# A change to a kernel

A Trainium2 kernel in raw Bass for eight cores. Each change is traced through the code before it is run; then its result is given, and at the end why.

## The inputs

From the reference program:

~~~python
D_MODEL = 1024
BATCH = 8
SEQ = 4096
DEPTH = 2
DEC_BATCH = 8
DEC_SEQ = 32
PAST_LEN = 4096
CHUNK = 64
N_EVEN = (DEPTH + 1) // 2
N_ODD = DEPTH // 2
POOL_GROUPS = 4
POOL_WINDOWS = (2, 4, 8, 16)
POOL_WIDTH = D_MODEL // 2
POOL_GROUP_DIM = POOL_WIDTH // POOL_GROUPS
POOL_HIST = max(POOL_WINDOWS) - 1
ATT_WIDTH = D_MODEL // 2
ATT_HEADS = 8
ATT_HEAD_DIM = ATT_WIDTH // ATT_HEADS
LEFT_CHUNKS = 8
BAND = LEFT_CHUNKS * CHUNK
REL_CLIP = 128
ML_WIDTH = D_MODEL
ML_HEADS = 4
ML_HEAD_DIM = ML_WIDTH // ML_HEADS
EVEN_IN = 2 * POOL_WIDTH + 4 * ATT_WIDTH
ODD_IN = 5 * ML_WIDTH + 2 * ML_HEADS
RMS_EPS = 1e-6
LN_EPS = 1e-6
def setup_inputs(seed: int = 0) -> dict:
    key = jax.random.key(seed)
    ks = jax.random.split(key, 20)
    nrm = jax.random.normal
    f32 = jnp.float32
    cache_rows = min(BAND, PAST_LEN)
    b_i = 0.1 * nrm(ks[16], (N_ODD, ML_HEADS), f32)
    b_f = jnp.linspace(3.0, 6.0, ML_HEADS, dtype=f32)[None, :] + 0.1 * nrm(ks[17], (N_ODD, ML_HEADS), f32)
    return {
        "x_prompt": nrm(ks[0], (BATCH, SEQ, D_MODEL), f32),
        "x_sample": nrm(ks[1], (DEC_BATCH, DEC_SEQ, D_MODEL), f32),
        "cache_pool": nrm(ks[2], (N_EVEN, DEC_BATCH, POOL_HIST, POOL_WIDTH), f32),
        "cache_k": nrm(ks[3], (N_EVEN, DEC_BATCH, cache_rows, ATT_HEADS, ATT_HEAD_DIM), f32),
        "cache_v": nrm(ks[4], (N_EVEN, DEC_BATCH, cache_rows, ATT_HEADS, ATT_HEAD_DIM), f32),
        "state_C": 0.05 * nrm(ks[5], (N_ODD, DEC_BATCH, ML_HEADS, ML_HEAD_DIM, ML_HEAD_DIM), f32),
        "state_n": 0.5 * jnp.abs(nrm(ks[6], (N_ODD, DEC_BATCH, ML_HEADS, ML_HEAD_DIM), f32)),
        "state_m": nrm(ks[7], (N_ODD, DEC_BATCH, ML_HEADS), f32),
        "norm_pre": 1.0 + 0.05 * nrm(ks[8], (DEPTH, D_MODEL), f32),
        "norm_post": 1.0 + 0.05 * nrm(ks[9], (DEPTH, D_MODEL), f32),
        "w_in_even": nrm(ks[10], (N_EVEN, D_MODEL, EVEN_IN), f32) * D_MODEL ** -0.5,
        "w_pool_mix": nrm(ks[11], (N_EVEN, POOL_GROUPS, POOL_GROUP_DIM, POOL_GROUP_DIM), f32) * POOL_GROUP_DIM ** -0.5,
        "pool_scale": 1.0 + 0.1 * nrm(ks[12], (N_EVEN, POOL_WIDTH), f32),
        "rel_bias": 0.5 * nrm(ks[13], (N_EVEN, ATT_HEADS, 2 * REL_CLIP + 1), f32),
        "w_out_even": nrm(ks[14], (N_EVEN, POOL_WIDTH + ATT_WIDTH, D_MODEL), f32) * (POOL_WIDTH + ATT_WIDTH) ** -0.5,
        "w_in_odd": nrm(ks[15], (N_ODD, D_MODEL, ODD_IN), f32) * D_MODEL ** -0.5,
        "b_gate_odd": jnp.concatenate([b_i, b_f], axis=-1),
        "mlstm_norm": 1.0 + 0.05 * nrm(ks[18], (N_ODD, ML_WIDTH), f32),
        "w_out_odd": nrm(ks[19], (N_ODD, ML_WIDTH, D_MODEL), f32) * ML_WIDTH ** -0.5,
    }
~~~

## The kernel

This version passes the check below. Parts that the changes do not touch are left out, as marked.

~~~python
import numpy as np
from contextlib import ExitStack
import concourse.bass as bass
import concourse.mybir as mybir
from concourse.bass_utils import run_bass_kernel_spmd
F32 = mybir.dt.float32
BF16 = mybir.dt.bfloat16
ALU = mybir.AluOpType
AF = mybir.ActivationFunctionType
AX = mybir.AxisListType
D = 1024
T = 4096
NS = 32
NMT = 8
NCH = 32
POOLW = (2, 4, 8, 16)
EPS = 1e-6
class Sig:
    def __init__(self, nc, stack, name, marks, by=1):
        self.name = name
        self.sem = stack.enter_context(nc.semaphore("s_" + name))
        self.marks = marks
        self.by = by
        self.n = 0
        self.layer = 0
# ... lines 26 to 30 left out
    def tick(self, *key):
        self.n += self.by
        self.marks[self.flat(key)] = self.n
        return self.sem, self.by
    def at(self, *key):
        if "second" not in self.marks:
            return self.sem, 1
        return self.sem, self.marks[self.flat(key)]
    def now(self):
        return self.sem, self.n
# ... lines 41 to 44 left out
    def wait_ge(self, sem, value):
        if self.met.get(sem.name, 0) < value:
            self.met[sem.name] = value
            self.e.wait_ge(sem, value)
class Banks:
    def __init__(self, marks, ring, layer=0):
        self.marks = marks
        self.layer = layer
        self.size = ring
        self.area = {}
        self.before = {}
# ... lines 56 to 58 left out
        self.before[key] = [self.held[a] for a in areas if a in self.held]
        for a in areas:
            self.held[a] = key
        self.area[key] = areas
    def ring(self, key):
# ... lines 64 to 76 stand in the diff
    "a_sq", "a_h", "a_bank", "a_tanh", "a_exp", "a_e4", "a_post", "a_kT", "a_m", "a_C", "a_hc", "a_ctr",
    "v_const", "v_e4", "v_hT", "v_V", "v_gate", "v_pool", "v_mix", "v_PT", "v_nrm", "v_att", "v_y",
    "v_m", "v_wv", "v_S", "v_st", "v_C", "v_out", "v_oT", "v_sg",
# ... lines 80 to 86 stand in the diff
W0_COL = {"u": 0, "q": 512, "k": 1024, "V": 1536, "gp": 2048, "ga": 2560}
GROUPS = (((0, 0, 4),), ((-1, 0, 4),), ((-2, 0, 3), (3, 3, 4)), ((-3, 0, 2), (2, 2, 4)), ((-4, 0, 1), (1, 1, 4)))
# ... lines 89 to 93 left out
def l0_order(banks):
    order = []
# ... lines 96 to 98 left out
    def after(n, *s):
        later.append([n, s])
# ... lines 101 to 106 left out
    def dense(item):
        kind = item[0]
        if kind == "call":
            order.extend(s for s in item[1:] if s[0] != "ld" or s[1] < 4 * NMT)
            return
        banks.ring(item)
        order.append(item)
# ... lines 114 to 121 stand in the diff
        return {"hT": 0.45, "mix": 0.25, "call": 0.0, "pool_p": 0.2}.get(item[0], 1.73)
    def in_proj(m):
        items = []
        for j in range(4):
            items.append(("V", m, j))
            if m == NMT - 1:
                items.append(("kt", m, j))
        for kind in ("k", "u", "q", "gp", "ga"):
            for c in range(3 if kind == "ga" else 4):
# ... lines 131 to 154 stand in the diff
                items.append(("out", g, 1))
# ... lines 156 to 164 stand in the diff
        step("sq", g)
        step("h", g)
        step("ld", g + 2)
    for g in (2, 3):
        step("sq", g)
    pending = []
    for r in range(-1, NMT):
        items = round_items(r)
        groups = groups_of(r) if r >= 0 else []
        total = sum(cost(i) for i in items)
        done = 0.0
        spread = len(groups) if r + 1 < NMT else 8
        for n, (hp, j) in enumerate(groups):
            banks.fill(("S", r, hp, j), "S")
            step("qk", r, hp, j)
# ... lines 180 to 191 stand in the diff
            dense(items.pop(0))
    while pending:
        pv(banks, order, *pending.pop(0))
    for item in round_items(NMT):
        dense(item)
    while later:
        passed()
    sample_order(banks, order)
    return order
def pv(banks, order, m, hp, j):
    if j == 0:
        banks.fill(("nd", m, hp), "nd")
    order.append(("pv", m, hp, j))
    if j == 4:
        order.append(("norm", m, hp))
def sample_order(banks, order):
# ... lines 208 to 213 left out
    banks.ring(("s_cpool",))
    order.append(("s_cpool",))
    for kind in ("u", "q", "k", "gp", "ga"):
# ... lines 217 to 222 stand in the diff
    banks.ring(("s_mix",))
    order.append(("s_mix",))
    for hp in range(4):
        banks.fill(("S", "s", hp, 0), "S")
        banks.fill(("nd", "s", hp), "nd")
        order.append(("s_att", hp))
# ... lines 229 to 235 stand in the diff
def rows_of(c):
    return NS if c == "s" else 128
# ... lines 238 to 241 left out
def l1_order(banks):
    order = []
# ... lines 244 to 250 left out
    def after(n, s):
        later.append([n, s])
    def put(s):
        kind = s[0]
        if kind in ("hT", "kT", "outT", "ctr", "cin"):
            banks.ring(s)
        elif kind in ("q", "gate", "k", "v", "o", "z", "out") and s not in banks.area:
            lead(s)
        elif kind in ("S", "gT"):
# ... lines 260 to 265 left out
        if kind in ("q", "gate", "k", "v", "o", "z", "out"):
# ... lines 267 to 287 left out
    def dense(c):
        r = tile_of(c)
        new = tile_chunks(r)[0] == c
        items = [("gate", r)] if new else []
        items += [("k", c, 0), ("k", c, 1), ("o", c, 0), ("z", c, 0), ("o", c, 1), ("z", c, 1), ("v", c, 0), ("v", c, 1)]
        if new:
            items += [("q", r, fc) for fc in range(8)]
        return items
# ... lines 296 to 376 left out
def build_nc(marks):
    nc = bass.Bass("TRN2", target_bir_lowering=False)
    def din(name, shape):
        return nc.dram_tensor(name, shape, F32, kind="ExternalInput").ap()
    def dout(name, shape):
        return nc.dram_tensor(name, shape, F32, kind="ExternalOutput").ap()
# ... lines 383 to 390 left out
    gpre = din("gpre", [128, 2, 8])
    gpost = din("gpost", [128, 2, D])
# ... lines 393 to 395 left out
    pscale = din("pscale", [128, 4])
# ... lines 397 to 399 left out
    corr = din("corr", [128, 4, 16])
    ident = din("ident", [128, 128])
# ... lines 402 to 420 left out
    x1d = nc.dram_tensor("x1d", [T, D], F32, kind="Internal").ap()
    x1sd = nc.dram_tensor("x1sd", [NS, D], F32, kind="Internal").ap()
    with ExitStack() as st:
        S = {n: Sig(nc, st, n, marks) for n in SIGNALS}
# ... lines 425 to 432 left out
        with ExitStack() as st0:
            def sb0(name, shape, dt=F32):
                return st0.enter_context(nc.sbuf_tensor(name, shape, dt))
# ... lines 436 to 438 left out
            E4 = sb0("E4", [128, 8, 4, 128], BF16)
            kR = sb0("kR", [128, 4, 12, 128], BF16)
            Vr = sb0("Vr", [128, 12, 512], BF16)
            qT = sb0("qT", [128, 2, 4, 512], BF16)
            xr = sb0("xr", [128, 2, D])
            h = sb0("h", [128, 2, D], BF16)
            hT = sb0("hT", [128, 8, 512], BF16)
            uT = sb0("uT", [128, 4, 528])
            gpT = sb0("gpT", [128, 4, 512], BF16)
            gaT = sb0("gaT", [128, 4, 512], BF16)
            pooledT = sb0("pooledT", [128, 4, 512], BF16)
            tA = sb0("tA", [128, 2, 528])
            tB = sb0("tB", [128, 2, 528])
            mixedT = sb0("mixedT", [128, 9, 512], BF16)
            ex = sb0("ex", [128, 3, 2, 512], BF16)
            tg = sb0("tg", [128, 2, 512])
            rr = sb0("rr", [128, 512])
            ysb = sb0("ysb", [128, D])
            xq = sb0("xq", [128, 2, D])
            junk = sb0("junk", [128, D], BF16)
            identf = sb0("identf", [128, 128])
            identb = sb0("identb", [128, 128], BF16)
            gpre_t = sb0("gpre_t", [128, 2, 8])
            gpost_t = sb0("gpost_t", [128, D])
            wmixb = sb0("wmixb", [128, 4, 128], BF16)
            pscale_t = sb0("pscale_t", [128, 4])
            corr_t = sb0("corr_t", [128, 4, 16])
            twos = sb0("twos", [128, 64], BF16)
            nhalf = sb0("nhalf", [128, 1])
            nb = sb0("nb", [128, 8, 2])
# ... lines 469 to 471 left out
            prs = sb0("prs", [128, 2, 2])
            ostg = tA[:, :, 0:512]
            biasf = xq[:].rearrange("p a (h d q) -> p (a h) d q", d=2, q=128)
            maskf = ysb[:, 0:256].rearrange("p (d q) -> p d q", d=2)
            hTs = tg[:, 0, 0:128].bitcast(BF16).rearrange("p (k t) -> p k t", k=8)
            uTs = tg[:, 0, 128:320].rearrange("p (g t) -> p g t", g=4)
            qTs = tg[:, 0, 320:384].bitcast(BF16).rearrange("p (g t) -> p g t", g=4)
            kTs = tg[:, 0, 384:448].bitcast(BF16).rearrange("p (g t) -> p g t", g=4)
            tgs = tg[:, 1, 0:256].rearrange("p (k g t) -> p k g t", k=2, g=4)
# ... lines 481 to 488 left out
            B = Banks(marks, 4)
            order = l0_order(B)
            gs_all = [(m, hp, j) for m in range(NMT) for hp, j in groups_of(m)]
            ex_slot = {k: n % 3 for n, k in enumerate(gs_all)}
            ex_prev = {k: gs_all[n - 3] if n >= 3 else None for n, k in enumerate(gs_all)}
            def bank(key):
                return pD[:, B.area[key][0], :]
            def att_chunk(m, hp):
                return 4 + hp if hp or m % 2 == 0 else 8
            def w_of(kind):
                return S["d_w" + {"kt": "k", "ut": "u"}.get(kind, kind)].at(0)
            def pe0(e):
                q = Seq(e)
                def need_free(key):
                    for sv in B.free(key, S):
# ... lines 504 to 529 left out
                for s in order:
# ... lines 531 to 587 left out
                    elif kind == "out" and s[1] != "s":
                        g, hf = s[1:]
# ... lines 590 to 654 left out
            def act0(e):
                q = Seq(e)
                def from_bank(key, out, src):
                    q.wait_ge(*S["pe_bank"].at(key))
                    e.copy(out=out, in_=src).then_inc(*S["a_bank"].tick(key))
                    B.emptied(key, S["a_bank"], *key)
                def square_out(key, nt, par):
                    q.wait_ge(*S["pe_out"].at(key))
                    q.wait_ge(*S["a_sq"].now())
# ... lines 664 to 675 stand in the diff
                        q.wait_ge(*S["a_sq"].now())
                        q.wait_ge(*S["a_post"].now())
                        e.activation(out=junk[:], in_=xr[:, g % 2, :], func=AF.Square, scale=1.0 / 32.0, accum_out=ms[:, g:g + 1]).then_inc(*S["a_sq"].tick(g))
                    elif kind == "h":
                        g = s[1]
                        q.wait_ge(*S["g_rs"].at(g))
                        if g >= 2:
                            q.wait_ge(*S["pe_hT"].at("hT", g - 2))
# ... lines 684 to 742 left out
                    elif kind == "kTc":
                        q.wait_ge(*S["pe_hT"].at(s))
                        src = bank(s).bitcast(BF16).rearrange("p (k t) -> p k t", k=8)[:, 0:4, :]
# ... lines 746 to 749 left out
                    elif kind == "s_feat":
                        src = bank(s)[:, 0:4 * NS].rearrange("p (c t) -> p c t", c=4)
# ... lines 752 to 764 left out
                    elif kind == "s_att":
# ... lines 766 to 770 left out
                        e.activation(out=ex[0:NS, hp % 2, :, 4 * NS:5 * NS], in_=pS[0:NS, :, 4 * NS:5 * NS], func=AF.Exp,
                                     scale=0.125).then_inc(*S["a_exp"].tick("s", hp))
# ... lines 773 to 778 left out
            def tanh_before(s, n):
                return tanhs[tanh_at[s] - n] if tanh_at[s] >= n else None
# ... lines 781 to 787 stand in the diff
                        q.wait_ge(*S["pe_bank"].at("mix", NMT - 1, 3))
                    elif m:
                        q.wait_ge(*S["pe_bank"].at("mix", m - 1, 3))
                    if m == NMT - 1:
                        q.wait_ge(*S["d_o0"].at("v", 3))
                        q.wait_ge(*S["d_o1"].at("k", 3))
# ... lines 794 to 821 stand in the diff
                    q.wait_ge(*S["v_nrm"].now())
                    e.tensor_tensor(out=r, in0=r, in1=gate, op=ALU.mult).then_inc(*S["v_nrm"].tick("rg", m, hp))
                    q.wait_ge(*S["v_nrm"].now())
                    if m == "s" and hp == 0:
                        q.wait_ge(*S["pe_out"].at("out", 4 * NMT - 1, 1))
                    elif m != "s" and m:
# ... lines 828 to 853 stand in the diff
                    if s[0] == "gp":
                        if m:
                            q.wait_ge(*S["v_mix"].at(m - 1, 3))
                        out = gpT[:, c, :]
                    else:
                        if m:
                            q.wait_ge(*S["v_nrm"].at("rg", m - 1, c))
                        out = gaT[:, c, :]
                    e.scalar_tensor_tensor(out=out, in0=tg[:, tanh_slot(s), :], scalar=1.0, in1=bank(s), op0=ALU.add,
                                           op1=ALU.mult).then_inc(*S["v_gate"].tick(s))
                    B.emptied(s, S["v_gate"], *s)
                def hT_out(key, out, nt, *ev):
                    q.wait_ge(*S["pe_hT"].at(key))
                    src = bank(key).bitcast(BF16).rearrange("p (k t) -> p k t", k=8)[:, :, 0:nt]
                    e.tensor_tensor(out=out, in0=src, in1=gpre_t[:, 0, :].unsqueeze(2).to_broadcast([128, 8, nt]), op=ALU.mult).then_inc(*S["v_hT"].tick(*ev))
                    B.emptied(key, S["v_hT"], *ev)
# ... lines 870 to 877 stand in the diff
                        q.wait_ge(*S["v_e4"].now())
                    if kind == "hT":
                        g = s[1]
                        hT_out(s, hT[:, :, (g % 4) * 128:(g % 4 + 1) * 128], 128, g)
                    elif kind == "V":
# ... lines 883 to 886 left out
                        e.tensor_copy(out=Vr[:, (4 * m + j) % 12, :], in_=bank(s)).then_inc(*S["v_V"].tick(s))
                        if m < NMT - 1:
# ... lines 889 to 896 stand in the diff
                        q.wait_ge(*S["pe_bank"].at(key))
                        q.wait_ge(*S["v_gate"].at("gp", m, 3))
                        if m:
                            q.wait_ge(*S["pe_out"].at("out", 4 * m - 1, 1))
                        e.scalar_tensor_tensor(out=mixedT[:, g, :], in0=bank(key), scalar=pscale_t[:, g:g + 1], in1=gpT[:, g, :], op0=ALU.mult,
                                               op1=ALU.mult).then_inc(*S["v_mix"].tick(m, g))
                        B.emptied(key, S["v_mix"], m, g)
                    elif kind == "qk":
# ... lines 905 to 911 left out
                        else:
                            i0, i1, d0 = TABLED[j]
                            lo = max(i0, parts(m, j)[0][1])
                            x = ex[:, b, :, lo * 128:i1 * 128].rearrange("p h (i t) -> p h i t", t=128)
                            t = E4[:, h0:h0 + 2, d0 + lo - i0:d0 + i1 - i0, :]
                        e.tensor_tensor(out=x, in0=x, in1=t, op=ALU.mult).then_inc(*S["v_PT"].tick(s[1:]))
                    elif kind == "norm":
# ... lines 919 to 926 stand in the diff
                        q.wait_ge(*S["a_tanh"].at(s))
                        src = bank(s)[:, 0:4 * NS].rearrange("p (c t) -> p c t", c=4)
                        e.scalar_tensor_tensor(out=(gpT if s[1] == "gp" else gaT)[:, :, 0:NS], in0=tgs[:, 0 if s[1] == "gp" else 1, :, :], scalar=1.0, in1=src,
                                               op0=ALU.add, op1=ALU.mult).then_inc(*S["v_gate"].tick(s))
                        B.emptied(s, S["v_gate"], *s)
                    elif kind == "s_tok" and s[1] == "V":
                        q.wait_ge(*S["pe_bank"].at(s))
# ... lines 934 to 940 stand in the diff
                        q.wait_ge(*S["pe_out"].at("out", 4 * NMT - 1, 1))
                        for g in range(4):
                            i = e.scalar_tensor_tensor(out=mixedT[:, g, 0:NS], in0=bank(s)[:, g * NS:(g + 1) * NS], scalar=pscale_t[:, g:g + 1],
# ... lines 944 to 958 left out
            def pool0(e):
                q = Seq(e)
                def sums(m, ut, n):
# ... lines 962 to 964 left out
                    for g in (2, 3):
                        w = POOLW[g]
                        last = ut[:, g, :]
                        base, lo, k, i = 16 - (w - 1), -(w - 1), 1, 0
# ... lines 969 to 972 left out
                        while k < w:
                            lo = lo + k
                            cnt = n - lo
                            hi = base + k
# ... lines 977 to 979 left out
                            last, base, k, i = tB[:, i % 2, :], 0, 2 * k, i + 1
                def rstd(g, nt, col):
                    q.wait_ge(*S["a_sq"].at(g))
                    e.tensor_scalar(out=ms[0:nt, col:col + 1], in0=ms[0:nt, col:col + 1], scalar1=EPS, scalar2=None, op0=ALU.add).then_inc(*S["g_rs"].tick("eps", g))
                    q.wait_ge(*S["g_rs"].now())
                    e.tensor_tensor(out=rs[0:nt, col:col + 1], in0=ms[0:nt, col:col + 1], in1=nhalf[0:nt, :], op=ALU.pow).then_inc(*S["g_rs"].tick(g))
                def post(g, nt, par):
                    q.wait_ge(*S["a_post"].at("out", g, 1))
                    q.wait_ge(*S["g_prs"].now())
                    e.tensor_tensor(out=prs[0:nt, par, 0:1], in0=pms[0:nt, par, 0:1], in1=pms[0:nt, par, 1:2], op=ALU.add).then_inc(*S["g_prs"].tick("sum", g))
                    q.wait_ge(*S["g_prs"].now())
# ... lines 991 to 998 stand in the diff
                e.memset(nhalf[:], -0.5).then_inc(*S["g_set"].tick("nhalf"))
                for kind in ("V", "k", "u", "q", "gp", "ga"):
                    co = W0_COL[kind]
                    e.dma_start(out=W0[:, :, co:co + 512], in_=w0in[:, :, co:co + 512]).then_inc(*S["d_w" + kind].tick(0))
                    if kind == "V":
                        e.memset(uT[:, :, 0:16], 0.0).then_inc(*S["g_set"].tick("uT"))
                        e.memset(twos[:], 2.0).then_inc(*S["g_set"].tick("twos"))
                e.dma_start(out=W0[:, :, 3072:4096], in_=w0out).then_inc(*S["d_wout"].tick(0))
                e.dma_start(out=wmixb[:], in_=wmix).then_inc(*S["d_wmix"].tick(0))
                for s in order:
                    if s[0] == "sq":
                        rstd(s[1], 128, s[1])
                    elif s[0] == "pool":
                        sums(s[1], uT, 512)
                    elif s[0] == "hist":
                        m = s[1]
# ... lines 1015 to 1025 stand in the diff
                        q.wait_ge(*S["pe_pv"].at(NMT - 2, 3, 4))
                        e.dma_start(out=Vr[:, 8:12, :], in_=cv.rearrange("(b p) f -> p b f", p=128)).then_inc(*S["d_cv"].tick(0))
# ... lines 1028 to 1036 stand in the diff
                started = False
                for s in order:
                    kind = s[0]
                    if kind == "ld":
                        g = s[1]
                        if g >= 2:
                            q.wait_ge(*S["a_h"].at(g - 2))
# ... lines 1044 to 1053 stand in the diff
                            e.dma_start(out=biasf[:, 4 * p:4 * p + 4, :, :], in_=biasT[:, 4 * p:4 * p + 4, 0:2, :]).then_inc(*S["d_bias"].tick(p))
                    elif kind == "V" and s[1] == NMT - 1:
                        j = s[2]
                        q.wait_ge(*S["a_bank"].at(s))
                        e.dma_start(out=o_v_p[j * 128:(j + 1) * 128, :], in_=ostg[:, 0, :]).then_inc(*S["d_o0"].tick("v", j))
                    elif kind == "kt":
                        j = s[2]
                        q.wait_ge(*S["a_bank"].at(s))
                        e.dma_start(out=o_k_p[j * 128:(j + 1) * 128, :], in_=ostg[:, 1, :]).then_inc(*S["d_o1"].tick("k", j))
                    elif kind == "pool_p":
                        q.wait_ge(*S["a_bank"].at(s))
                        e.dma_start(out=o_pool_p, in_=ostg[0:15, 0, :]).then_inc(*S["d_o0"].tick("pool_p"))
                    elif kind == "xq":
                        g = s[1]
                        if g >= 2:
                            q.wait_ge(*S["d_y%d" % (g % 2)].at(g - 2))
# ... lines 1070 to 1076 stand in the diff
                    elif kind == "s_x":
                        e.dma_start(out=xr[0:NS, 0, :], in_=xs).then_inc(*S["d_x0"].tick("s"))
                        q.wait_ge(*S["d_y0"].at(4 * NMT - 2))
                        q.wait_ge(*S["d_y1"].at(4 * NMT - 1))
                        e.dma_start(out=biasS_sb, in_=biasS.rearrange("p h d q -> p (h d q)")).then_inc(*S["d_bias"].tick("s"))
                        q.wait_ge(*S["d_o0"].at("pool_p"))
                        e.dma_start(out=ostg[0:15, 0, :], in_=cpool).then_inc(*S["d_o0"].tick("cpool"))
                    elif kind == "s_tok":
                        which = s[1]
                        q.wait_ge(*S["a_bank"].at(s))
                        if which == "ut":
                            e.dma_start(out=o_pool_s, in_=ostg[17:32, 0, :]).then_inc(*S["d_o0"].tick("pool_s"))
                        elif which == "kt":
# ... lines 1090 to 1096 stand in the diff
            with nc.Block() as block:
# ... lines 1098 to 1103 left out
        with ExitStack() as st1:
# ... lines 1105 to 1110 left out
            xr = sb1("xr1", [128, 2, D])
            h = sb1("h1", [128, 2, D], BF16)
            hT = sb1("hT1", [128, 8, 512], BF16)
# ... lines 1114 to 1126 left out
            xq = sb1("xq1", [128, 2, D])
            ysb = sb1("ysb1", [128, D])
            junk = sb1("junk1", [128, D], BF16)
            gpost_t = sb1("gpost1_t", [128, D])
            identf = sb1("identf1", [128, 128])
            identb = sb1("identb1", [128, 128], BF16)
            tri_t = sb1("tri_t", [128, 128])
            gpre_t = sb1("gpre1_t", [128, 2, 8])
# ... lines 1135 to 1149 left out
            prs = sb1("prs1", [128, 2, 2])
# ... lines 1151 to 1430 left out
                e.tensor_copy(out=identb[:], in_=identf[:]).then_inc(*S["v_const"].tick("identb1"))
                q.wait_ge(*S["d_c1"].at("consts"))
                e.tensor_scalar(out=bgc[0:4, :], in0=bgc[0:4, :], scalar1=-1.0, scalar2=None, op0=ALU.mult).then_inc(*S["v_const"].tick("nbf"))
                e.tensor_scalar(out=gml_t[:], in0=gml_t[:], scalar1=0.25, scalar2=None, op0=ALU.mult).then_inc(*S["v_const"].tick("gml"))
# ... lines 1435 to 1647 left out
                        e.tensor_tensor(out=a, in0=pms[0:nt, sl2(c), 0:1], in1=pms[0:nt, sl2(c), 1:2], op=ALU.add).then_inc(*S["g_prs"].tick("sum1", c))
                        q.wait_ge(*S["g_prs"].now())
                        e.tensor_scalar(out=a, in0=a, scalar1=EPS, scalar2=None, op0=ALU.add).then_inc(*S["g_prs"].tick("eps1", c))
                        q.wait_ge(*S["g_prs"].now())
                        e.tensor_tensor(out=b, in0=a, in1=nhalf[0:nt, :], op=ALU.pow).then_inc(*S["g_prs"].tick("l1", c))
# ... lines 1653 to 1655 left out
                        e.tensor_tensor(out=x, in0=ysb[0:nt, :], in1=x, op=ALU.add).then_inc(*S["g_res"].tick("l1", c))
# ... lines 1657 to 1735 left out
    corr = np.ones((128, 4, 16), np.float32)
# ... lines 1737 to 1748 left out
        marks = {}
# ... lines 1750 to 1753 left out
    biasT, mask5, biasS, corr = _host_consts(f(rel_bias))
# ... lines 1755 to 1782 left out
    pool_p = gather("pool_p", (15, 512))[None]
# ... lines 1784 to 1789 left out
~~~

## The check

Each version is built for the chip and then run in the instruction-level simulator with its race detector on. The run must end, and the outputs must be finite and agree with the reference within bounds. A version can fail by a data race, a semaphore race, a deadlock, NaN or inf, wrong values, a read of memory that it has not written, or a refusal by the build. The simulator fills memory that was never written with NaN and refuses most reads of bytes that still belong to an earlier tile.

## Change 1, to the kernel above

~~~diff
--- before.py
+++ after.py
@@ -64,13 +64,12 @@
         self.fill(key, self.n % self.size)
         self.n += 1
     def emptied(self, key, sig, *event):
-        self.marks[("emptied", self.layer, key)] = (sig.name,) + event
+        self.marks.setdefault(("emptied", self.layer, key), {})[sig.name] = event
     def free(self, key, sigs):
         out = []
         for k in self.before[key]:
-            ev = self.marks.get(("emptied", self.layer, k))
-            if ev is not None:
-                out.append(sigs[ev[0]].at(*ev[1:]))
+            for name, event in self.marks.get(("emptied", self.layer, k), {}).items():
+                out.append(sigs[name].at(*event))
         return out
 SIGNALS = (
     "pe_hT", "pe_bank", "pe_S", "pe_pv", "pe_out", "pe_kT", "pe_ro", "pe_upd", "pe_outT",
@@ -80,7 +79,7 @@
     "g_set", "g_rs", "g_sum", "g_u", "g_res", "g_prs", "g_ln", "g_zero",
 )
 LOADS = (
-    "d_const", "d_x0", "d_x1", "d_xq0", "d_xq1", "d_y0", "d_y1", "d_o0", "d_o1", "d_bias", "d_mask", "d_small", "d_wmix",
+    "d_ident", "d_gpre", "d_const", "d_x0", "d_x1", "d_xq0", "d_xq1", "d_y0", "d_y1", "d_o0", "d_o1", "d_bias", "d_mask", "d_small", "d_wmix",
     "d_wV", "d_wk", "d_wu", "d_wq", "d_wgp", "d_wga", "d_wout", "d_ck", "d_cv", "d_x1s",
     "d_c1", "d_x10", "d_x11", "d_ctr0", "d_ctr1", "d_n", "d_w1g", "d_w1k", "d_w1o", "d_w1z", "d_w1v", "d_w1q", "d_w1out",
 )
@@ -114,8 +113,10 @@
         passed()
         if kind in ("gp", "ga"):
             after(1, "gate", *item)
-        elif kind == "out" and item[2] == 1:
-            after(1, "post", item[1])
+        elif kind == "out":
+            after(1, "y", *item[1:])
+            if item[2] == 1:
+                after(1, "rms", item[1])
         elif kind == "mix":
             after(1, "mixed", item[1], item[2])
     def cost(item):
@@ -131,24 +132,36 @@
                 items.append((kind, m, c))
             if kind == "u":
                 items.append(("call", ("pool", m)))
-                items.append(("pool_p", m, 0) if m == NMT - 1 else ("call", ("hist", m)))
+                if m == NMT - 1:
+                    items.append(("pool_p", m, 0))
         if m + 1 < NMT:
             g = 4 * (m + 1)
             for at, what in ((4, (("sq", g),)), (6, (("sq", g + 1),)), (9, (("h", g), ("ld", g + 2))), (12, (("h", g + 1), ("ld", g + 3))),
                              (17, (("sq", g + 2),)), (20, (("sq", g + 3),))):
                 items.insert(at, ("call",) + what)
         return items
+    def spread_pool(m, items):
+        at = items.index(("call", ("pool", m))) + 1
+        for g in range(4):
+            at += 1
+            items.insert(at, ("call", ("pooled", m, g)) + ((("hist", m),) if g == 3 and m < NMT - 1 else ()))
+            at += 1
     def round_items(r):
         items = []
+        new = in_proj(r + 1) if r + 1 < NMT else []
+        if new:
+            spread_pool(r + 1, new)
+        g0 = 4 * (r + 1)
+        if new:
+            n = 4 if r + 1 == NMT - 1 else 2
+            first, new = new[:n], new[n:]
+            items.extend([("hT", g0), ("call", ("h", g0 + 2), ("ld", g0 + 4)), ("hT", g0 + 1), ("call", ("h", g0 + 3), ("ld", g0 + 5))])
+            items.extend(first)
+            items.extend([("hT", g0 + 2), ("hT", g0 + 3)])
         if 0 <= r < NMT:
             items.append(("ga", r, 3))
-        for j in range(4):
-            if r + 1 < NMT:
-                g = 4 * (r + 1) + j
-                items.append(("hT", g))
-                if j < 2:
-                    items.append(("call", ("h", g + 2), ("ld", g + 4)))
-            if r >= 1:
+        if r >= 1:
+            for j in range(4):
                 g = 4 * (r - 1) + j
                 items.append(("call", ("xq", g)))
                 items.append(("out", g, 0))
@@ -156,9 +169,7 @@
         if 0 <= r < NMT:
             for g in range(4):
                 items.append(("mix", r, g))
-        if r + 1 < NMT:
-            items.extend(in_proj(r + 1))
-        return items
+        return items + new
     for g in (0, 1):
         step("ld", g)
     for g in (0, 1):
@@ -180,12 +191,10 @@
             if n == 0:
                 done += cost(items[0])
                 dense(items.pop(0))
-                if pending:
-                    pv(banks, order, *pending.pop(0))
             while items and done < total * (n + 1) / spread - 0.2:
                 done += cost(items[0])
                 dense(items.pop(0))
-            if pending:
+            if len(pending) == 2:
                 pv(banks, order, *pending.pop(0))
             pending.append((r, hp, j))
         while items:
@@ -217,6 +226,8 @@
         banks.ring(("s_feat", kind))
         order.append(("s_feat", kind))
     order.append(("s_pool",))
+    for g in range(4):
+        order.append(("s_pooled", g))
     for kind in ("ut", "kt", "V"):
         banks.ring(("s_tok", kind))
         order.append(("s_tok", kind))
@@ -229,7 +240,8 @@
     for hf in range(2):
         banks.ring(("out", "s", hf))
         order.append(("out", "s", hf))
-    order.append(("post", "s"))
+        order.append(("y", "s", hf))
+    order.append(("rms", "s"))
 CHUNKS = ["s"] + list(range(NCH))
 def tile_of(c):
     return "s" if c == "s" else c // 4
@@ -664,12 +676,15 @@
                     q.wait_ge(*S["a_post"].now())
                     e.activation(out=junk[0:nt, 0:512], in_=bank(key)[0:nt, :], func=AF.Square, scale=1.0 / 32.0,
                                  accum_out=pms[0:nt, par, key[2]:key[2] + 1]).then_inc(*S["a_post"].tick(key))
-                q.wait_ge(*S["v_e4"].at("nb"))
-                for hh in range(8):
-                    q.wait_ge(*S["d_bias"].at(1))
-                    e.activation(out=E4[:, hh, 1:3, :], in_=biasf[:, hh, :, :], func=AF.Exp, bias=nb[:, hh, 0:1], scale=1.0).then_inc(*S["a_e4"].tick(hh))
+                e4_done = False
                 for s in order:
                     kind = s[0]
+                    if kind == "gp" and not e4_done:
+                        e4_done = True
+                        q.wait_ge(*S["v_e4"].at("nb"))
+                        q.wait_ge(*S["d_bias"].at(1))
+                        for hh in range(8):
+                            e.activation(out=E4[:, hh, 1:3, :], in_=biasf[:, hh, :, :], func=AF.Exp, bias=nb[:, hh, 0:1], scale=1.0).then_inc(*S["a_e4"].tick(hh))
                     if kind == "sq":
                         g = s[1]
                         q.wait_ge(*S["d_x%d" % (g % 2)].at(g))
@@ -781,7 +796,7 @@
             biasS_sb = xq[:].rearrange("p a f -> p (a f)")[:, 0:1280]
             def dve0(e):
                 q = Seq(e)
-                def pool(m, ut, n, first):
+                def pool(m):
                     q.wait_ge(*(S["a_bank"].at("u", m, 3) if m != "s" else S["a_bank"].at("s_feat", "u")))
                     if m == "s":
                         q.wait_ge(*S["a_bank"].at("s_cpool"))
@@ -794,28 +809,28 @@
                     elif m == "s":
                         q.wait_ge(*S["d_o0"].at("pool_p"))
                         q.wait_ge(*S["pe_bank"].at("s_cpool"))
-                    for g, w in enumerate(POOLW):
-                        last = ut[:, g, :]
-                        if g < 2:
-                            base, lo, k, i = 16 - (w - 1), -(w - 1), 1, 0
-                            while k < w:
-                                lo = lo + k
-                                cnt = n - lo
-                                hi = base + k
-                                q.wait_ge(*S["v_pool"].now())
-                                e.tensor_tensor(out=tA[:, i % 2, 0:cnt], in0=last[:, hi:hi + cnt], in1=last[:, hi - k:hi - k + cnt],
-                                                op=ALU.add).then_inc(*S["v_pool"].tick("sum", m, g, i))
-                                last, base, k, i = tA[:, i % 2, :], 0, 2 * k, i + 1
+                def pooled(m, g, ut, n, first):
+                    w = POOLW[g]
+                    last = ut[:, g, :]
+                    if g < 2:
+                        base, lo, k, i = 16 - (w - 1), -(w - 1), 1, 0
+                        while k < w:
+                            lo = lo + k
+                            cnt = n - lo
+                            hi = base + k
                             q.wait_ge(*S["v_pool"].now())
-                        else:
-                            q.wait_ge(*S["g_sum"].at(m, g))
-                            last = tB[:, 0 if g == 2 else 1, :]
-                        if first:
-                            q.wait_ge(*S["d_const"].at(5))
-                            e.tensor_tensor(out=last[:, 0:16], in0=last[:, 0:16], in1=corr_t[:, g, :], op=ALU.mult).then_inc(*S["v_pool"].tick("corr", m, g))
-                            q.wait_ge(*S["v_pool"].now())
-                        e.scalar_tensor_tensor(out=pooledT[:, g, 0:n], in0=last[:, 0:n], scalar=1.0 / w, in1=ut[:, g, 16:16 + n], op0=ALU.mult,
-                                               op1=ALU.subtract).then_inc(*S["v_pool"].tick(m, g))
+                            e.tensor_tensor(out=tA[:, i % 2, 0:cnt], in0=last[:, hi:hi + cnt], in1=last[:, hi - k:hi - k + cnt],
+                                            op=ALU.add).then_inc(*S["v_pool"].tick("sum", m, g, i))
+                            last, base, k, i = tA[:, i % 2, :], 0, 2 * k, i + 1
+                        q.wait_ge(*S["v_pool"].now())
+                    else:
+                        q.wait_ge(*S["g_sum"].at(m, g))
+                        last = tB[:, 0 if g == 2 else 1, :]
+                    if first:
+                        e.tensor_tensor(out=last[:, 0:16], in0=last[:, 0:16], in1=corr_t[:, g, :], op=ALU.mult).then_inc(*S["v_pool"].tick("corr", m, g))
+                        q.wait_ge(*S["v_pool"].now())
+                    e.scalar_tensor_tensor(out=pooledT[:, g, 0:n], in0=last[:, 0:n], scalar=1.0 / w, in1=ut[:, g, 16:16 + n], op0=ALU.mult,
+                                           op1=ALU.subtract).then_inc(*S["v_pool"].tick(m, g))
                 def norm(m, hp, n, r, gate, out, key):
                     q.wait_ge(*S["pe_pv"].at(*key))
                     e.reciprocal(out=r, in_=pDn[:, 0:n]).then_inc(*S["v_nrm"].tick("rc", m, hp))
@@ -828,26 +843,27 @@
                         q.wait_ge(*S["pe_out"].at("out", 4 * m - 1, 1) if hp else S["pe_out"].at("out", 4 * m - 5, 1) if m >= 2 else S["v_nrm"].now())
                     e.tensor_tensor(out=out, in0=pN[:, 0:n], in1=r, op=ALU.mult).then_inc(*S["v_att"].tick(m, hp))
                     B.emptied(("nd", m, hp), S["v_att"], m, hp)
-                def post(g, nt, par):
-                    q.wait_ge(*S["g_prs"].at(g))
+                def y(g, hf, nt):
+                    key = ("out", g, hf)
+                    q.wait_ge(*S["a_post"].at(key))
                     if g == "s":
                         q.wait_ge(*S["g_res"].at(4 * NMT - 1))
                     elif g:
                         q.wait_ge(*S["g_res"].at(g - 1))
-                    for hf in range(2):
-                        key = ("out", g, hf)
-                        e.scalar_tensor_tensor(out=ysb[0:nt, hf * 512:(hf + 1) * 512], in0=bank(key)[0:nt, :], scalar=prs[0:nt, par, 1:2],
-                                               in1=gpost_t[0:nt, hf * 512:(hf + 1) * 512], op0=ALU.mult, op1=ALU.mult).then_inc(*S["v_y"].tick(g, hf))
-                        B.emptied(key, S["v_y"], g, hf)
-                q.wait_ge(*S["d_const"].at(0))
+                    e.tensor_tensor(out=ysb[0:nt, hf * 512:(hf + 1) * 512], in0=bank(key)[0:nt, :], in1=gpost_t[0:nt, hf * 512:(hf + 1) * 512],
+                                    op=ALU.mult).then_inc(*S["v_y"].tick(g, hf))
+                    B.emptied(key, S["v_y"], g, hf)
+                q.wait_ge(*S["d_ident"].at(0))
                 e.tensor_copy(out=identb[:], in_=identf[:]).then_inc(*S["v_const"].tick("identb"))
-                q.wait_ge(*S["d_small"].at(0))
-                e.tensor_scalar(out=nb[:], in0=nb[:], scalar1=-1.0, scalar2=None, op0=ALU.mult).then_inc(*S["v_e4"].tick("nb"))
-                q.wait_ge(*S["d_const"].at(5))
-                e.tensor_scalar(out=pscale_t[:], in0=pscale_t[:], scalar1=0.5, scalar2=None, op0=ALU.mult).then_inc(*S["v_const"].tick("pscale"))
-                q.wait_ge(*S["d_mask"].at(0))
-                for d in (0, 3):
-                    e.tensor_copy(out=E4[:, :, d, :], in_=maskf[:, 1, :].unsqueeze(1).to_broadcast([128, 8, 128])).then_inc(*S["v_e4"].tick("mask", d))
+                q.wait_ge(*S["d_gpre"].at(0))
+                def tables():
+                    q.wait_ge(*S["d_const"].at("all"))
+                    e.tensor_scalar(out=pscale_t[:], in0=pscale_t[:], scalar1=0.5, scalar2=None, op0=ALU.mult).then_inc(*S["v_const"].tick("pscale"))
+                    q.wait_ge(*S["d_small"].at(0))
+                    e.tensor_scalar(out=nb[:], in0=nb[:], scalar1=-1.0, scalar2=None, op0=ALU.mult).then_inc(*S["v_e4"].tick("nb"))
+                    q.wait_ge(*S["d_mask"].at(0))
+                    for d in (0, 3):
+                        e.tensor_copy(out=E4[:, :, d, :], in_=maskf[:, 1, :].unsqueeze(1).to_broadcast([128, 8, 128])).then_inc(*S["v_e4"].tick("mask", d))
                 def gate(s):
                     m, c = s[1:]
                     q.wait_ge(*S["a_tanh"].at(s))
@@ -870,8 +886,11 @@
                 e4_done = False
                 for s in order:
                     kind = s[0]
-                    if kind == "qk" and not e4_done:
+                    if s == ("pooled", 0, 0):
+                        tables()
+                    elif kind == "qk" and not e4_done:
                         e4_done = True
+                        q.wait_ge(*S["v_const"].now())
                         q.wait_ge(*S["a_e4"].at(7))
                         e.tensor_tensor(out=E4[:, :, 1, :], in0=E4[:, :, 1, :], in1=maskf[:, 0, :].unsqueeze(1).to_broadcast([128, 8, 128]),
                                         op=ALU.mult).then_inc(*S["v_e4"].tick("d0"))
@@ -889,8 +908,10 @@
                             B.emptied(s, S["v_V"], *s)
                     elif kind == "gate":
                         gate(s[1:])
-                    elif kind == "pool":
-                        pool(s[1], uT, 512, s[1] == 0)
+                    elif kind == "pooled":
+                        if s[2] == 0:
+                            pool(s[1])
+                        pooled(s[1], s[2], uT, 512, s[1] == 0)
                     elif kind == "mixed":
                         m, g = s[1:]
                         key = ("mix", m, g)
@@ -919,8 +940,8 @@
                         m, hp = s[1:]
                         q.wait_ge(*S["v_gate"].at("ga", m, hp))
                         norm(m, hp, 512, rr[:, :], gaT[:, hp, :], mixedT[:, att_chunk(m, hp), :], (m, hp, 4))
-                    elif kind == "post":
-                        post(s[1], 128 if s[1] != "s" else NS, s[1] % 2 if s[1] != "s" else 0)
+                    elif kind == "y":
+                        y(s[1], s[2], 128 if s[1] != "s" else NS)
                     elif kind == "s_hT":
                         hT_out(s, hTs[:, :, :], NS, "s")
                     elif kind == "s_feat" and s[1] in ("gp", "ga"):
@@ -934,7 +955,9 @@
                         q.wait_ge(*S["v_pool"].now())
                         e.tensor_copy(out=Vs, in_=bank(s)[0:NS, :]).then_inc(*S["v_V"].tick("s"))
                     elif kind == "s_pool":
-                        pool("s", uTs, NS, False)
+                        pool("s")
+                    elif kind == "s_pooled":
+                        pooled("s", s[1], uTs, NS, False)
                     elif kind == "s_mix":
                         q.wait_ge(*S["pe_bank"].at(s))
                         q.wait_ge(*S["v_gate"].at("s_feat", "gp"))
@@ -991,8 +1014,11 @@
                     e.tensor_scalar(out=prs[0:nt, par, 0:1], in0=prs[0:nt, par, 0:1], scalar1=EPS, scalar2=None, op0=ALU.add).then_inc(*S["g_prs"].tick("eps", g))
                     q.wait_ge(*S["g_prs"].now())
                     e.tensor_tensor(out=prs[0:nt, par, 1:2], in0=prs[0:nt, par, 0:1], in1=nhalf[0:nt, :], op=ALU.pow).then_inc(*S["g_prs"].tick(g))
-                def residual(g, nt, x):
+                def residual(g, nt, par, x):
                     q.wait_ge(*S["v_y"].at(g, 1))
+                    q.wait_ge(*S["g_prs"].now())
+                    e.tensor_scalar(out=ysb[0:nt, :], in0=ysb[0:nt, :], scalar1=prs[0:nt, par, 1:2], scalar2=None, op0=ALU.mult).then_inc(*S["g_res"].tick("scale", g))
+                    q.wait_ge(*S["g_res"].now())
                     e.tensor_tensor(out=x, in0=ysb[0:nt, :], in1=x, op=ALU.add).then_inc(*S["g_res"].tick(g))
                 def load_w(name, dst, cols):
                     e.dma_start(out=W0[:, :, cols], in_=dst).then_inc(*S[name].tick(0))
@@ -1015,11 +1041,11 @@
                         q.wait_ge(*S["v_pool"].at(m, 3))
                         q.wait_ge(*S["g_sum"].now())
                         e.tensor_copy(out=uT[:, :, 1:16], in_=uT[:, :, 513:528]).then_inc(*S["g_u"].tick(m))
-                    elif s[0] == "post" and s[1] != "s":
+                    elif s[0] == "rms" and s[1] != "s":
                         g = s[1]
                         post(g, 128, g % 2)
                         q.wait_ge(*S["d_xq%d" % (g % 2)].at(g))
-                        residual(g, 128, xq[:, g % 2, :])
+                        residual(g, 128, g % 2, xq[:, g % 2, :])
                     elif s[0] == "s_x":
                         q.wait_ge(*S["a_h"].at(4 * NMT - 1))
                         e.dma_start(out=ckb, in_=ck.rearrange("(b p) f -> p b f", p=128)).then_inc(*S["d_ck"].tick(0))
@@ -1028,9 +1054,9 @@
                         rstd("s", NS, 32)
                     elif s[0] == "s_pool":
                         sums("s", uTs, NS)
-                    elif s[0] == "post":
+                    elif s[0] == "rms":
                         post("s", NS, 0)
-                        residual("s", NS, xr[0:NS, 0, :])
+                        residual("s", NS, 0, xr[0:NS, 0, :])
                 fence(q, 0)
             def sp0(e):
                 q = Seq(e)
@@ -1044,10 +1070,10 @@
                         e.dma_start(out=xr[:, g % 2, :], in_=xp[g * 128:(g + 1) * 128, :]).then_inc(*S["d_x%d" % (g % 2)].tick(g))
                     if kind == "sq" and not started:
                         started = True
-                        e.dma_start(out=identf[:], in_=ident).then_inc(*S["d_const"].tick(0))
-                        for n, (dst, src) in enumerate(((gpre_t[:], gpre), (gpost_t[:], gpost[:, 0, :]), (pscale_t[:], pscale), (corr_t[:], corr))):
-                            q.wait_ge(*S["d_const"].now())
-                            e.dma_start(out=dst, in_=src).then_inc(*S["d_const"].tick(n + 2))
+                        e.dma_start(out=identf[:], in_=ident).then_inc(*S["d_ident"].tick(0))
+                        e.dma_start(out=gpre_t[:], in_=gpre).then_inc(*S["d_gpre"].tick(0))
+                        for dst, src in ((pscale_t[:], pscale), (corr_t[:], corr), (gpost_t[:], gpost[:, 0, :])):
+                            e.dma_start(out=dst, in_=src).then_inc(*S["d_const"].tick("all"))
                         e.dma_start(out=nb[:], in_=biasT[:, :, 2, 0:2]).then_inc(*S["d_small"].tick(0))
                         e.dma_start(out=maskf, in_=mask5[:, 0:5:4, :]).then_inc(*S["d_mask"].tick(0))
                         for p in range(2):
@@ -1070,7 +1096,7 @@
                         else:
                             q.wait_ge(*S["a_e4"].at(7))
                         e.dma_start(out=xq[:, g % 2, :], in_=xp[g * 128:(g + 1) * 128, :]).then_inc(*S["d_xq%d" % (g % 2)].tick(g))
-                    elif kind == "post" and s[1] != "s":
+                    elif kind == "rms" and s[1] != "s":
                         g = s[1]
                         q.wait_ge(*S["g_res"].at(g))
                         e.dma_start(out=x1d[g * 128:(g + 1) * 128, :], in_=xq[:, g % 2, :]).then_inc(*S["d_y%d" % (g % 2)].tick(g))
@@ -1090,7 +1116,7 @@
                             e.dma_start(out=o_k_s, in_=ostg[0:NS, 1, :]).then_inc(*S["d_o1"].tick("k_s"))
                         else:
                             e.dma_start(out=o_v_s, in_=ostg[0:NS, 0, :]).then_inc(*S["d_o0"].tick("v_s"))
-                    elif kind == "post":
+                    elif kind == "rms":
                         q.wait_ge(*S["g_res"].at("s"))
                         e.dma_start(out=x1sd, in_=xr[0:NS, 0, :]).then_inc(*S["d_x1s"].tick("out"))
                 fence(q, 0)
~~~

### Trace

1. Hunks in order.
 - `emptied`/`free`: one mark per signal instead of one per bank key.
 - `LOADS`: adds `d_ident`, `d_gpre`.
 - `dense`: `out` queues `y` per half, then `rms`.
 - `in_proj`/`spread_pool`/`round_items`: `hist` moves behind `pooled` 3, pooling is spread out, and `hT`, `ga`, `out`, `mix` are reordered.
 - `pv` now lags by two groups.
 - Sample order: `s_pooled`, `y`, `rms`.
 - ACT: E4 exps move to the first `gp`.
 - DVE: `pool` split into `pool`/`pooled`; `post` becomes `y`; `tables()` is deferred.
 - Pool engine: `residual` scales `ysb` by `prs`.
 - SP: constants go on three semaphores; `post` becomes `rms`.

2. Bank marks. `setdefault(..., {})[sig.name] = event` keeps the last event of each signal, and `free` returns one wait for each. `Sig` stores `self.name = name`, so `sigs[name]` resolves. The second build overwrites equal keys. A key marked by two signals would now wait for both, which is stricter. Closed.

3. Constants. Three DMAs each call `S["d_const"].tick("all")`: n = 16, 32, 48, so the mark ends at 48. The one printed waiter, `d_const.at("all")` in `tables()`, asks for the full 48, and no printed wait uses an intermediate value. The Trainium skill's DMA page warns that in-flight DMAs sharing a semaphore make intermediate values meaningless; only the total is used here. `identf` and `gpre_t` have their own semaphores, waited for before `identb` and before the first `hT_out`. `corr_t`, `pscale_t` and `gpost_t` are read after `tables()` on the same engine. The loads are closed by `if s == ("pooled", 0, 0): tables()`, the in-place scaling of `pscale_t` by the added `q.wait_ge(*S["v_const"].now())` at the first `qk`.

4. Does ACT's wait for `nb` at the first `gp` form a cycle? For m=0 the list from index 16 is pool, sq6, pooled0, q0, pooled1, q1, pooled2, sq7, pooled3, q2, q3, gp0. DVE reaches `tables()` at pooled0, needing SP loads issued at the first `sq`. None lies behind gp0 in ACT's order. Closed.

5. `y` and `residual`. Out (g,0) queues `y g 0`, emitted after the next dense item, out (g,1); `y g 1` and `rms g` follow the item after that. `y` waits for `a_post` of its half and `g_res` of g-1, whose final mark is the add reading `ysb`. Pool waits for `v_y.at(g, 1)`, then `g_prs.now()`, scales, waits for `g_res.now()` and adds. Operands are SBUF, so the GpSimd ban on PSUM holds. Multiplying by `prs` after `gpost_t` gives the same product. Closed by those waits.

6. Round order, at r=0 with g0=4. New list: hT4, call, hT5, call, V(1,0), V(1,1), hT6, hT7, then `("ga", 0, 3)`. The old list placed `("ga", r, 3)` first, before any `hT` of tile r+1. `in_proj` still emits `range(3 if kind == "ga" else 4)`, so chunk 3 of tile r is projected only in round r.
 Question: does `hT` still hold tile 0 when ga(0,3) reads it?
 The buffer is `hT = sb0("hT", [128, 8, 512], BF16)`, with no tile parity. DVE writes `hT[:, :, (g % 4) * 128:(g % 4 + 1) * 128]`: g=4 goes to columns 0:128, g=5 to 128:256, g=6 to 256:384, g=7 to 384:512. Those are precisely tile 0's 512 columns.

7. What holds the writes back? `hT_out` prints one wait before its write: `q.wait_ge(*S["pe_hT"].at(key))`, the completion of that transpose. In the old order this was enough: ga(0,3) stood before the transpose in PE program order, and the Trainium skill's TensorE page states that matmuls complete in program order. Now transposes 4 to 7 precede ga(0,3). `pe_hT` of hT7 says nothing about ga(0,3), so the DVE write of columns 384:512 can run while ga(0,3) streams them.

8. Can the read wait for that write instead? PE's ga lines are among those left out. A wait keyed to its own tile would be `v_hT` at g=3, already met. The bank wait is computable: ring keys in sequence are hT4, hT5, V0, V1, hT6, hT7, ga. With four slots, ga takes the bank of V0, and `free` returns V0's drain (`v_V`). DVE's V0 copy is before hT7 in DVE order, so this does not cover `v_hT(7)`. The V items precede hT6/hT7 and cannot cover them either. On the printed lines, the read of columns 384:512 and the DVE write have no order between them.

9. If some unseen wait did cover v_hT(7), ga(0,3) would then use tile 1's activations. `gaT[:, 3, :]` gates tile 0's attention for hp=3 through `rr * gate`, so finite wrong values would follow. The defect repeats at r = 1 to 6: at r=3 the writes are g=16 to 19 before ga(3,3), at r=6 g=28 to 31 before ga(6,3). At r=7 `new` is empty, no hT is written, and ga(7,3) is right. At r=-1 no ga exists. Either way the version fails.

10. Pooling at m=7. `ostg = tA[:, :, 0:512]`; `pool_p` is staged there by ACT, yet now precedes pooled0..3. Costs in round 6 total 65.28 over 20 groups, 3.264 each. Done is 46.05 after u3 at group 13 (threshold 45.50). Group 14 (48.76) takes pool, pool_p, pooled0, q0, pooled1, q1 to 49.71. Group 15's `qk` follows, then pooled2, q2, pooled3. So if ACT's unseen wait at pool_p names `v_pool` of (7,3), ACT blocks before group 15's exp while DVE's product for that group waits for the exp ahead of pooled3: a cycle. If it names (7,1), no qk intervenes. That line is left out; the question stays open and lies later in the run.

11. `hist` stands after pooled 3 in its call and Pool waits for `v_pool.at(m, 3)`; closed. For `pv`, pending reaches two, with three `ex` slots and `ex_prev` at n-3; the qk of group n stands before `pv` of n-2 and after `pv` of n-3, so the freed slot comes earlier in order. Closed.

12. Weighing. The moved `ga(r,3)` is met first, in round 0, and breaks the kernel on every schedule: either an unordered PE read against the DVE write of `hT`, or, if covered, the wrong tile's data. The printed waits leave it unordered, and the detector would report that before values are compared. The possible pool_p cycle would come only in round 6. A data race on `hT` is the forecast, with wrong values as the alternative.

Verdict before the run: it fails with a data race (chance of passing: 4 in 100).

### Result

The version failed with a data race.

~~~text
RaceCondition: Single-core race (core 0)
WRITE(hT) without proper synchronization with prior op READ(hT) which is PE instruction #269, but this WRITE is only synchronized with PE instructions through #260.
Prior Instruction I-360 :  PE Matmult out=[dt.float32@pD_set+512:[[2048, 128], [1, 512]]] in=[dt.bfloat16@hT_set:[[4096, 128], [1, 512]], dt.bfloat16@W0_set+2944:[[32768, 128], [1, 128]]] start_tensor_calc=True stop_tensor_calc=False tile_size=(128, 128) tile_position=(0, 0) 
Current Instruction I-6309 : DVE TensorTensor out=[dt.bfloat16@hT_set+256:[[4096, 128], [512, 8], [1, 128]]] in=[dt.bfloat16@pD_set+3072:[[4096, 128], [1, 1024]], dt.float32@gpre_t_set:[[16, 128], [1, 8], [0, 128]]] op=AluOpType.mult  update:S[s_v_hT]++1
~~~

## Trying a fix

Steps 6 and 7 found it: the read at `W0_set+2944` in bank 1 is ga(0,3), #269; the write at `hT_set+256` from bank 3 is hT6's, ordered only through #260. The read must precede hT4, without its gate overtaking norm(r-1,3).

~~~diff
--- before.py
+++ after.py
@@ -133,6 +133,4 @@
             if kind == "u":
                 items.append(("call", ("pool", m)))
-                if m == NMT - 1:
-                    items.append(("pool_p", m, 0))
         if m + 1 < NMT:
             g = 4 * (m + 1)
@@ -147,4 +145,6 @@
             items.insert(at, ("call", ("pooled", m, g)) + ((("hist", m),) if g == 3 and m < NMT - 1 else ()))
             at += 1
+        if m == NMT - 1:
+            items.insert(at, ("pool_p", m, 0))
     def round_items(r):
         items = []
@@ -153,4 +153,6 @@
             spread_pool(r + 1, new)
         g0 = 4 * (r + 1)
+        if 0 <= r < NMT:
+            items.append(("ga", r, 3))
         if new:
             n = 4 if r + 1 == NMT - 1 else 2
@@ -159,6 +161,4 @@
             items.extend(first)
             items.extend([("hT", g0 + 2), ("hT", g0 + 3)])
-        if 0 <= r < NMT:
-            items.append(("ga", r, 3))
         if r >= 1:
             for j in range(4):
@@ -192,4 +192,6 @@
                 done += cost(items[0])
                 dense(items.pop(0))
+                while pending:
+                    pv(banks, order, *pending.pop(0))
             while items and done < total * (n + 1) / spread - 0.2:
                 done += cost(items[0])
~~~

PE order puts the old `hT` reads before the transposes that `pe_hT` signals. Draining `pending` behind the first item puts norm(r-1,3) before the gate that waits for its `rg`, and before out(24,0) in round 7, where threshold 1.87 exceeds 1.73. Moving `pool_p` behind pooled(7,3) removes step 10's possible cycle over `tA`. Ring banks shift and left-out waits remain unseen, so a hidden second fault is the main risk. Chance of passing: 72 in 100.

The patched version failed with a data race.

~~~text
RaceCondition: Single-core race (core 0)
WRITE(pms) without proper synchronization with prior op READ(pms) which is Pool instruction #56, but this WRITE is only synchronized with Pool instructions through #54.
Prior Instruction I-7609 :  PL TensorTensor out=[dt.float32@prs_set:[[4, 128], [1, 1]]] in=[dt.float32@pms_set:[[4, 128], [1, 1]], dt.float32@pms_set+1:[[4, 128], [1, 1]]] op=AluOpType.add  update:S[s_g_prs]++1
Current Instruction I-5100 : ACT Activation out=[dt.bfloat16@junk_set:[[1024, 128], [1, 512]], dt.float32@pms_set:[[4, 128], [1, 1]]] in=[dt.float32@pD_set+1024:[[2048, 128], [1, 512]], 0, 0.03125, 0] func=ActivationFunctionType.Square  update:S[s_a_post]++1
~~~

### A second try, on top of the first

The `hT` race is gone; a second fault now shows. In `square_out` ACT writes `pms[0:nt, par, ...]`; Pool's "sum" for the earlier tile of the same parity, #56, still reads both columns, and the write is ordered only through #54. `square_out` waits for `pe_out`, `a_sq` and `a_post`, never for Pool. Before the change DVE's `post` waited for `g_prs.at(g)` before each `v_y`, and `v_y` frees the bank that a later out reuses, so PE carried Pool's read to ACT. The new `y` waits for `a_post` and `g_res` of g-1, so that path no longer covers g. The repair must order each write behind the sum of g-2, and for "s", parity 0, behind that of 30. A wait in `square_out` does so without holding `y`, whose point is to drain banks before `prs`.

~~~diff
--- before.py
+++ after.py
@@ -674,4 +674,8 @@
                     B.emptied(key, S["a_bank"], *key)
                 def square_out(key, nt, par):
+                    if key[1] == "s":
+                        q.wait_ge(*S["g_prs"].at("sum", 4 * NMT - 2))
+                    elif key[1] >= 2:
+                        q.wait_ge(*S["g_prs"].at("sum", key[1] - 2))
                     q.wait_ge(*S["pe_out"].at(key))
                     q.wait_ge(*S["a_sq"].now())
~~~

The sum is the only printed Pool reader of `pms`, so waiting for its mark closes the reported pair for both halves. No cycle is expected: rms of g-2 is queued by out(g-2,1) and emitted after out(g-1,0), before out(g,0), and the drain of `later` emits rms(30) before the sample. The remaining risk is another order that the old `v_y` carried, or a fault in later rounds and the left-out `pool_p` lines. Chance of passing: 76 in 100.

The patched version passed the check.

The run confirms the whole patch against the check, not its hunks singly; it was not run on a chip. Both races are cured: `ga` again precedes the transposes, and `square_out` waits for Pool's sum. Emptying `pending` behind each round's first item gives up the lag of two there. The need to move `pool_p` rests on left-out waits. "The only printed Pool reader of `pms`" holds for layer 0; layer 1 prints "sum1" too. The second try's places for `rms` hold inside a round only. Behind a round's last out the next dense item is a `mix`, so `rms` comes there, still before the next out. rms(30) comes behind out(31,0), and the drain of `later` emits rms(31); both precede the sample.

## Why change 1 failed

The rule that decides the first fault, from code and message: of PE's own work, a wait on a transpose covers what stands up to that transpose, not what PE issues after it. Before change 1, ga(r,3) stood ahead of the next tile's transposes in `round_items`, and PE's program-order completion (the Trainium skill's TensorE page) protected the tile that `hT` holds.

A chip would be harmed (not run): engines are unsynchronized, so ga can read tile 1's columns. Columns 0:256 are likely already replaced, since V(1,1) precedes ga on PE.

The second run gives another rule: a wait that is dropped also takes away every order that other engines drew from it and that no other wait carries. DVE's old wait for `g_prs` made the freed bank a sign that Pool had finished with `pms`. PE's next out and ACT's wait for `pe_out` passed that sign on to the next square of the same parity. The new `y` frees the bank without it, so the reuse of `pms` needs some other order behind Pool's sum; the patch gives it a wait in `square_out`.

The trace in hindsight. The forecast was right. Steps 6 to 8 decided it. They followed the hT7 copy, columns 384:512; the message names the same defect one copy earlier. Step 8's ring count, with ga taking V0's bank, is borne out. Step 5's "Closed by those waits" is false for `pms`: the first try's run reported that race, and the wait for Pool's sum removed it. Step 11's "closed" misses round 7: 1.73 < 1.87 admits out(24,0) at group 0, ahead of pv(6,3,4), likely a deadlock (not run; PE's out waits are left out). The patched version empties `pending` first. Step 10 rested on left-out waits, and its 20 groups on the left-out `groups_of`; its cycle stays unproven, since the patched version moves `pool_p` behind pooled(7,3).

To carry over. When a static order is rearranged around a buffer that holds one tile, check that every last reader of the old tile is still ordered before an event that the overwriter waits for, by its engine's order or through other waits. When a wait is dropped, check which other engines drew their order from it.
